# A change to a kernel

A Trainium2 kernel in Tile. Each change is traced through the code before it is run; then its result is given, and at the end why.

## The inputs

From the reference program:

~~~python
D_MODEL = 1024
BATCH = 1
SEQ = 512
DEPTH = 2
HEAD_DIM = 64
EPS = 1e-6
NEG_INF = -1e30
A_HEADS = 8
A_BRANCHES = ((128, 1), (512, 4), (2048, 16))
T5_BUCKETS = 32
T5_MAX_DIST = 1024
B_HEADS = 8
B_Q_RANK = 768
B_KV_RANK = 256
B_NOPE = 64
B_ROPE = 32
B_V = 64
ROPE_BASE = 10000.0
ATTN_BLOCK = 128
C_GROUPS = 8
C_GROUP_W = 64
C_CHUNK = 128
C_WIDTH = C_GROUPS * C_GROUP_W
D_HEADS = 8
GRID_W = 64
NA_ROWS = 8
NA_COLS = 16
FFN_HIDDEN = -(-8 * D_MODEL // (3 * 256)) * 256
A_WIDTH = A_HEADS * HEAD_DIM
D_WIDTH = D_HEADS * HEAD_DIM
EVEN_IN = 3 * A_WIDTH + B_Q_RANK + B_KV_RANK + B_ROPE
EVEN_MIX = A_WIDTH + B_HEADS * B_V
ODD_IN = 2 * C_WIDTH + 3 * D_WIDTH
ODD_MIX = C_WIDTH + D_WIDTH
N_EVEN = (DEPTH + 1) // 2
N_ODD = DEPTH // 2
DEPTH_2 = 1
HEAD_SIZE = 64
D_RWKV = D_MODEL
N_HEADS_RWKV = D_RWKV // HEAD_SIZE
DECAY_RANK = 64
AAA_RANK = 64
GATE_RANK = 128
VRES_RANK = 32
D_CONV = D_MODEL
CONV_WIDTH = 31
D_FF = 4 * D_MODEL
RMS_EPS = 1e-6
LN_EPS = 1e-5
DEPTH_3 = 1
def setup_inputs(seed=0):
    out = dict(first_inputs(seed))
    for name, value in second_inputs(seed + 1).items():
        if name != "x":
            out[name + "_2"] = value
    for name, value in third_inputs(seed + 2).items():
        if name != "x":
            out[name + "_3"] = value
    return out
def setup_inputs(seed=0):
    import zlib
    import numpy as np
    out = dict(_drawn_inputs(seed))
    spreads = {}
    factors = {'w_decay_up_2': 5.265,
     'k_k_2': 2.712,
     'gn_gain_2': 4.637,
     'gn_bias_2': 8.0,
     'conv_b_2': 8.0,
     'conv_ln_gain_2': 4.426,
     'conv_ln_bias_2': 8.0,
     'rel_bias_3': 6.65,
     'norm_mix_g_3': 3.576,
     'm_conv_w_3': 3.237,
     'm_conv_b_3': 200.0,
     'm_norm_g_3': 27.861,
     'da_lambda_3': 8.0,
     'da_norm_g_3': 25.915,
     'norm_ffn_g_3': 4.461,
     'ffn_conv_b_3': 4.79,
     'norm_ple_g_3': 200.0,
     'w_ple_gate_3': 28.744,
     'norm_final_g_3': 24.369,
     'p_3': 8.0,
     'w_ple_3': 8.0}
    for name, (base, spread) in spreads.items():
        noise = np.random.default_rng([zlib.crc32(name.encode()), seed]).standard_normal(out[name].shape)
        drawn = base * np.exp(spread * noise) if base else spread * noise
        out[name] = __import__('jax').numpy.asarray(drawn.astype(out[name].dtype))
    for name, factor in factors.items():
        out[name] = (out[name] * factor).astype(out[name].dtype)
    return out
~~~

## The kernel

This version passes the check below. Parts that the changes do not touch are left out, as marked.

~~~python
import math
from contextlib import ExitStack
import numpy as np
import concourse.bass as bass
import concourse.tile as tile
from concourse import mybir
F32 = mybir.dt.float32
F32R = mybir.dt.float32r
I32 = mybir.dt.int32
AF = mybir.ActivationFunctionType
ALU = mybir.AluOpType
AX = mybir.AxisListType
PSUM = bass.MemoryType.PSUM
T = 512
NB = 4
BIG = 1.0e30
LAST = (2, 2)
def fr(ap):
    return ap.bitcast(F32)
class Prog:
    def __init__(self, tc, ctx, a, dbg=None):
# ... lines 22 to 24 left out
        self.cp = pool("const", bufs=1)
        self.xp = pool("resid", bufs=1)
        self.hp = pool("acts", bufs=1)
        self.wp = pool("weights", bufs=2)
        self.sp = pool("small", bufs=2)
# ... lines 30 to 34 left out
        self.x = [self.xp.tile([128, T], F32, name=f"x{c}") for c in range(8)]
        self.ident = self.cp.tile([128, 128], F32, name="ident")
        nc.scalar.dma_start(out=self.ident, in_=a["k_ident"])
# ... lines 38 to 43 stand in the diff
        self.ptags, self.palias, self.pp_ = tags, alias, p
    def ps(self, kind, name):
        tag = self.palias.get(kind, kind)
        return self.pp_.tile([128, T], F32, tag=tag, name=name, bufs=self.ptags[tag])
    def tmp(self, name, parts=128):
        return self.sp.tile([parts, T], F32, tag="tmp", name=name, bufs=3)
    def sq(self, name):
        return self.sp.tile([128, T], F32, tag="sq", name=name, bufs=2)
    def dump(self, name, ap_or_fn):
        if self.dbg is not None and name in self.dbg:
            ap_or_fn(self.dbg[name])
    def params(self, group, items):
# ... lines 56 to 58 left out
        out = self.cp.tile([128, nt * 128], F32, name=f"par_{group}")
        stages = [self.tmp(f"parst_{group}{i}")[:, 0:128] for i in range(nt)]
# ... lines 61 to 80 left out
    def wsplit(self, n, width, loads, perm=None):
        nc = self.nc
        m = max(1, 512 // width)
        parts = []
        with self.tc.high_priority():
            raw = self.wp.tile([128, n, width], F32, tag="raw", name="raw")
            for dst, src in loads:
                nc.sync.dma_start(out=dst(raw), in_=src)
            for k in range(0, n, m):
                r = raw[:, k:min(n, k + m), :]
                hi = self.wp.tile([128, min(m, n - k), width], F32R, tag="whi", name="whi", bufs=4)
                lo = self.wp.tile([128, min(m, n - k), width], F32R, tag="wlo", name="wlo", bufs=4)
# ... lines 93 to 101 stand in the diff
        first = nc.tensor.matmul(ps, lhsT=whi, rhs=xhi, start=start, stop=False)
        nc.tensor.matmul(ps, lhsT=whi, rhs=xlo, start=False, stop=False)
        nc.tensor.matmul(ps, lhsT=wlo, rhs=xhi, start=False, stop=stop)
        return first
    def issue_after(self, ins, earlier):
        self.tc.add_manual_dep(ins.ins, earlier.ins.name,
                               mybir.DependencyInfo(mybir.DependencyClass.NoSync, mybir.DependencyReason.DATA),
                               reason="issue order")
    def queue_after_sum(self, ins, k):
# ... lines 111 to 132 stand in the diff
                        hi, lo = w_of(k)
                        i = self.mm3(pss[mi][0:w, :], hi[:, off:off + w], lo[:, off:off + w], xh, xl,
                                     k0 + k == 0, k0 + k == nk - 1)
                        self.queue_after_sum(i, k0 + k)
            self.last_mm = i
            for mi, (tid, off, w) in enumerate(tiles):
                evac(tid, pss[mi][0:w, :])
    def gemm_tm(self, W, kbase, act, c0, width, evac):
        nk = len(act)
        pss = [self.pg.tile([128, T], F32, tag="g", name="psg") for _ in range(NB)]
        for k0 in range(0, nk, 2):
            n = min(2, nk - k0)
            w_of = self.slab(W, kbase + k0, n, [(c0, width)])
            for b in range(NB):
                for k in range(n):
                    xh, xl = act[k0 + k]
                    s = slice(b * 128, (b + 1) * 128)
                    hi, lo = w_of(k)
                    i = self.mm3(pss[b][:, 0:width], xh[:, s], xl[:, s], hi, lo,
                                 k0 + k == 0, k0 + k == nk - 1)
                    self.queue_after_sum(i, k0 + k)
        for b in range(NB):
            evac(b, pss[b][:, 0:width])
    def hbuf(self, c, pool=None, tag="h"):
        pool = pool or self.hp
        return (pool.tile([128, T], F32R, tag=f"{tag}hi{c}", name=f"{tag}hi{c}"),
                pool.tile([128, T], F32R, tag=f"{tag}lo{c}", name=f"{tag}lo{c}"))
    def split(self, t, c, pool=None, tag="h", gain=None):
        nc = self.nc
        hi, lo = self.hbuf(c, pool, tag)
        if gain is None:
            nc.scalar.copy(hi, t)
            nc.vector.tensor_tensor(out=lo, in0=t, in1=fr(hi), op=ALU.subtract)
        else:
            nc.scalar.activation(out=hi, in_=t, func=AF.Copy, scale=gain)
            self.split_ins = nc.vector.scalar_tensor_tensor(out=lo, in0=t, scalar=gain, in1=fr(hi), op0=ALU.mult, op1=ALU.subtract)
        return hi, lo
    def sqadd(self, ss, t, c, scale=1.0):
        nc = self.nc
        if c == 0:
            nc.scalar.activation(out=ss, in_=t, func=AF.Square, scale=scale)
        else:
            sq = self.sq("sq")
            nc.scalar.activation(out=sq, in_=t, func=AF.Square, scale=scale)
            (nc.gpsimd if c < 4 else nc.vector).tensor_tensor(out=ss, in0=ss, in1=sq, op=ALU.add)
    def sumsq(self, tiles, scale=None, before=None):
        ss = self.sp.tile([128, T], F32, tag="ss", name="ss")
# ... lines 180 to 184 left out
        for c, t in enumerate(tiles):
            sc = scale(c) if scale else 1.0
            if c < n - 1:
                self.sqadd(ss, t, c, scale=sc)
            else:
                self.nc.scalar.activation(out=last, in_=t, func=AF.Square, scale=sc)
        return [ss, last]
    def colsum(self, sss, after=None):
# ... lines 193 to 202 stand in the diff
    def rsqrt_col(self, v, n=NB, st=""):
        nc = self.nc
        yi = self.sp.tile([128, n], I32, tag="rs_y" + st, name="rs_y")
# ... lines 206 to 217 left out
    def bcast(self, y, pool=None, tag="RSTD"):
# ... lines 219 to 222 left out
        nc.vector.tensor_tensor(out=yl, in0=y, in1=fr(yh), op=ALU.subtract)
        ps = self.ps("t", "ps_bc")
        for i, v in enumerate((yh, yl)):
            d = self.sp.tile([128, NB, 128], F32R, tag="sq", name="diag")
            nc.vector.tensor_tensor(out=d, in0=self.ident.unsqueeze(1).to_broadcast([128, NB, 128]),
                                    in1=fr(v).unsqueeze(2).to_broadcast([128, NB, 128]), op=ALU.mult)
            nc.tensor.matmul(ps, lhsT=self.ones_r, rhs=d.rearrange("p a b -> p (a b)"), start=i == 0, stop=i == 1)
        o = (pool or self.sp).tile([128, T], F32, tag=tag, name=tag, bufs=2)
        nc.scalar.copy(o, ps)
        return o
    def rstd(self, ss, n, eps, bc=True, after=None):
        nc = self.nc
        s = self.colsum(ss, after)
# ... lines 236 to 239 left out
    def norm_in(self, gain):
        act = {}
        def before(c):
            act[c] = self.split(self.x[c], c, gain=self.col(gain[0], gain[1] + c))
        ss = self.sumsq(self.x, before=before)
        act = [act[c] for c in range(8)]
        y, R = self.rstd(ss, 1024, 1e-6)
        self.norm_ins = self.sum_ins
        return act, y, R
    def resid(self, tid, ps):
        self.nc.vector.tensor_tensor(out=self.x[tid], in0=self.x[tid], in1=ps, op=ALU.add)
    def load_x(self, src):
        nc = self.nc
        with self.tc.tile_pool(name="xload", bufs=1) as p:
            xt = [p.tile([128, 1024], F32, name=f"xt{b}") for b in range(NB)]
            with self.tc.high_priority():
                for b in range(NB):
                    nc.sync.dma_start(out=xt[b], in_=src[b * 128:(b + 1) * 128, :])
            for c in range(8):
                ps = self.ps("st"[c % 2], "ps_x")
                for b in range(NB):
                    nc.tensor.transpose(ps[:, b * 128:(b + 1) * 128], xt[b][:, c * 128:(c + 1) * 128], self.ident)
                if c % 2:
                    nc.scalar.copy(self.x[c], ps)
                else:
                    nc.vector.tensor_copy(self.x[c], ps)
def fm_groups(c0, n, per=4, last=()):
    out, m = [], 0
    sizes = [per] * ((n - sum(last)) // per) + list(last)
# ... lines 269 to 272 left out
class Block1:
# ... lines 274 to 277 left out
    def attend(self, scores, bias, vt, odd, po):
        nc = self.nc
        PT = self.app.tile([128, NB, T], F32, tag="PT", name="PT", bufs=2)
        for qb in range(NB):
# ... lines 282 to 302 left out
            if qb % 2:
                nc.scalar.copy(dv, sv)
            else:
                nc.vector.tensor_copy(dv, sv)
        s = slice(64 * odd, 64 * odd + 64)
# ... lines 308 to 311 left out
        def f(b, ps, c0=0):
            nc.scalar.activation(out=v[:, b, c0:c0 + ps.shape[-1]], in_=ps, func=AF.Copy, scale=y[:, b:b + 1])
        return f
    def toeplitz_table(self, tab, onehot, add, nh, name):
# ... lines 316 to 320 left out
        for c in range(0, n, T):
            w = min(T, n - c)
            oh, ad, o = self.tmp("oh")[0:32, 0:w], self.tmp("ad")[0:nh, 0:w], self.tmp("o")[0:nh, 0:w]
# ... lines 324 to 327 left out
            nc.vector.scalar_tensor_tensor(out=o, in0=ps[0:nh, 0:w], scalar=-1.0, in1=ad, op0=ALU.mult, op1=ALU.subtract)
# ... lines 329 to 335 left out
    def toeplitz(self, d, h, base, width, tag):
        t = self.app.tile([128, width], F32, tag=tag, name=tag, bufs=2)
        row = d[h, 0:1, 0:1]
        n = d.shape[-1]
        self.nc.gpsimd.dma_start(out=t, in_=bass.AP(tensor=row.tensor, offset=row.offset + base,
                                                    ap=[[n - 1, 128], [1, width]]))
        return t
    def layer0(self):
        nc, a, tc = self.nc, self.a, self.tc
        with ExitStack() as st:
            self.attn_pools(st)
# ... lines 347 to 356 stand in the diff
            for h in range(8):
                nc.gpsimd.memset(qz[h][(64 if h % 2 == 0 else 0):(128 if h % 2 == 0 else 64), :], 0.0)
            def ev_q(m, ps):
                for e in range(2):
                    s = slice(64 * e, 64 * e + 64)
# ... lines 362 to 365 left out
            self.gemm_fm(W, 0, act, fm_groups(0, 4), ev_q)
            self.gemm_fm(W, 0, act, fm_groups(512, 4), ev_k)
            tabA = self.toeplitz_table(a["t5_bias"], a["k_ohA"], a["k_logA"], 8, "tabA")
            self.gemm_tm(W, 0, act, 1024, 512, self.evac_v(v, y))
            ssq = self.sp.tile([128, T], F32, tag="ss", name="ssq")
            sskv = self.sp.tile([128, T], F32, tag="ss", name="sskv")
            cq, kpe = {}, {}
            def ev_c(m, ps):
                if m == 8:
                    t = self.tmp("kpe")
                    nc.vector.tensor_tensor(out=t[64:96, :], in0=ps, in1=R[0:32, :], op=ALU.mult)
                    kpe[0] = self.rope(t[64:96, :], CR[64:96, :], SR[64:96, :])
                    return
                t = self.tmp("cq")
                nc.vector.tensor_tensor(out=t, in0=ps, in1=R, op=ALU.mult)
                if m < 6:
                    cq[m] = self.split(t, m, ap, "c", self.col("ev_q_gain", m))
                    self.sqadd(ssq, t, m)
                else:
                    cq[m] = self.split(t, m, ap, "c", self.col("ev_kv_gain", m - 6))
                    self.sqadd(sskv, t, m - 6)
            gr = fm_groups(1536, 8)
            gr.append(([(2560, 32)], [(8, 0, 32)]))
            self.gemm_fm(W, 0, act, gr, ev_c)
# ... lines 390 to 400 stand in the diff
                def sc(qb, ps, h=h):
                    nc.tensor.matmul(ps, lhsT=qz[h][:, qb * 128:(qb + 1) * 128], rhs=kt[h // 2], start=True, stop=True)
                if h % 2 == 0:
                    po = self.ps("o", "ps_pv")
                self.attend(sc, lambda qb: Th[:, 384 - 128 * qb:896 - 128 * qb], lambda kb, h=h: v[:, kb, h * 64:h * 64 + 64], h % 2, po)
                if h % 2:
# ... lines 407 to 425 stand in the diff
                kh[h] = ap.tile([96, T], F32, tag=f"k{h}", name=f"mk{h}")
                nc.scalar.copy(kh[h][64:96, :], kpe[0])
# ... lines 428 to 435 stand in the diff
                    for k in range(2):
                        self.mm3(ps, *[w[:, j * 128:(j + 1) * 128] for w in w_of(k)], *ckv[k], k == 0, k == 1)
                    for e in range(2):
                        s = slice(64 * e, 64 * e + 64)
                        nc.vector.tensor_tensor(out=kh[g * 4 + j * 2 + e][0:64, :], in0=ps[s, :], in1=Rkv[s, :], op=ALU.mult)
                for b in range(NB):
                    ps = self.pg.tile([128, T], F32, tag="g", name="psg")
                    s = slice(b * 128, (b + 1) * 128)
                    for k in range(2):
                        self.mm3(ps[:, 0:256], ckv[k][0][:, s], ckv[k][1][:, s], *[w[:, 256:512] for w in w_of(k)], k == 0, k == 1)
                    ev2(b, ps[:, 0:256], g * 256)
            with self.tc.high_priority(offset=self.fill_offset):
                self.gemm_fm(a["ev_w_out"][0], 0, [mix[i] for i in range(4)], fm_groups(0, 8), self.resid)
            for h in range(8):
                def sc(qb, ps, h=h):
                    nc.tensor.matmul(ps, lhsT=qh[h][:, qb * 128:(qb + 1) * 128], rhs=kh[h], start=True, stop=True)
# ... lines 452 to 454 left out
                if h % 2:
                    mix[4 + h // 2] = self.split(po, 4 + h // 2)
            self.dump("b_out", lambda d: [nc.sync.dma_start(out=d[i], in_=fr(mix[4 + i][0])) for i in range(4)])
            self.gemm_fm(a["ev_w_out"][0], 4, [mix[4 + i] for i in range(4)], fm_groups(0, 8, last=LAST), self.resid)
    def rope(self, t, C, S):
        nc = self.nc
        sw = self.tmp("kswap")[64:96, :]
        nc.vector.stream_shuffle(sw, t, mask=[(i + 16) % 32 for i in range(32)])
        nc.vector.tensor_tensor(out=sw, in0=sw, in1=S, op=ALU.mult)
        o = self.ap.tile([96, T], F32, name="kper")[64:96, :]
        nc.vector.tensor_tensor(out=o, in0=t, in1=C, op=ALU.mult)
        nc.vector.tensor_tensor(out=o, in0=o, in1=sw, op=ALU.add)
        return o
    def ffn_swiglu(self, layer, extra=None):
# ... lines 469 to 471 left out
        with self.tc.tile_pool(name="ffn", bufs=1) as fp:
            if extra is not None:
                extra = extra(fp)
            for c0, n in ((0, 12), (12, 10)):
                hid = {}
                part = {}
                def ev(tid, ps):
                    kind, c = tid
                    t = fp.tile([128, T], F32, tag="ff" + kind, name="ff" + kind, bufs=3)
                    nc.vector.tensor_tensor(out=t, in0=ps, in1=R, op=ALU.mult)
                    if kind == "g":
# ... lines 483 to 486 left out
                    else:
                        nc.gpsimd.tensor_tensor(out=t, in0=t, in1=part[c], op=ALU.mult)
                        hid[c] = self.split(t, c, fp, "hid")
                groups = []
                for c in range(0, n, 2):
                    f = (c0 + c) * 128
                    groups.append(([(f, 256), (2816 + f, 256)],
                                   [(("g", c), 0, 128), (("g", c + 1), 128, 128), (("u", c), 256, 128), (("u", c + 1), 384, 128)]))
                self.gemm_fm(Wgu, 0, act, groups, ev)
                self.gemm_fm(Wd, c0, [hid[c] for c in range(n)], fm_groups(0, 8, last=LAST if c0 else ()), self.resid)
    def layer1(self):
# ... lines 498 to 508 left out
        with ExitStack() as st:
# ... lines 510 to 512 left out
            W = a["od_w_in"][0]
# ... lines 514 to 517 left out
            mask = ap.tile([128, 3, 256], F32, name="mask")
            nc.scalar.dma_start(out=mask, in_=a["k_maskNA"])
# ... lines 520 to 534 left out
            self.gemm_tm(W, 0, act, 512, 512, ev_vs)
# ... lines 536 to 558 left out
            perm = lambda t: t.rearrange("p (i b c) -> p i b c", b=4, c=16)
# ... lines 560 to 593 left out
            for h in range(8):
# ... lines 595 to 632 left out
                if h % 2:
                    c = 4 + h // 2
                    hi, lo = self.hbuf(c)
                    nc.scalar.copy(perm(hi), permo(po))
                    nc.vector.tensor_tensor(out=perm(lo), in0=permo(po), in1=fr(perm(hi)), op=ALU.subtract)
                    mix[c] = (hi, lo)
            self.dump("d_out", lambda d: [nc.sync.dma_start(out=d[i], in_=fr(mix[4 + i][0])) for i in range(4)])
            self.gemm_fm(a["od_w_out"][0], 4, [mix[4 + i] for i in range(4)], fm_groups(0, 8, last=LAST), self.resid)
class Block2:
    def ada(self, pool):
        nc, a = self.nc, self.a
        c = self.cp.tile([128, 8], F32, name="c_act")
        nc.scalar.activation(out=c, in_=self.col("c_2", 0, 8), func=AF.Silu)
        self.mod = self.cp.tile([128, 48], F32, name="mod")
        for g in range(6):
# ... lines 648 to 662 left out
            gs = slice(g * 8, g * 8 + 8)
            nc.vector.tensor_tensor(out=self.mod[:, gs], in0=self.mod[:, gs], in1=self.col("ada_b_2", g * 8, 8), op=ALU.add)
            yield
    def modulated(self, R, A, sh):
        nc = self.nc
        act = []
        for c in range(8):
            t = self.tmp("h")
            hi, lo = self.hbuf(c)
            nc.vector.scalar_tensor_tensor(out=t, in0=self.x[c], scalar=A[:, c:c + 1], in1=R, op0=ALU.mult, op1=ALU.mult)
            nc.scalar.activation(out=hi, in_=t, func=AF.Identity, bias=sh[:, c:c + 1])
            self.split_ins = nc.vector.scalar_tensor_tensor(out=lo, in0=t, scalar=sh[:, c:c + 1], in1=fr(hi),
                                                            op0=ALU.add, op1=ALU.subtract)
            act.append((hi, lo))
        return act
    def double_norm(self, gain, eps1, eps2):
        nc = self.nc
        gq = self.sp.tile([128, 8, 2], F32, tag="gq", name="gq", bufs=1)
        nc.vector.tensor_copy(gq[:, :, 0], self.ones[:, 0:8])
# ... lines 682 to 686 left out
        ps = self.ps("s", "ps_sum2")
        with self.tc.high_priority():
            for c in range(8):
                sq = self.tmp("sqn")
                nc.scalar.activation(out=sq, in_=self.x[c], func=AF.Square)
                for b in range(NB):
                    first = c == 0 and b == 0
                    nc.tensor.matmul(ps[:, 0:8] if first else ps[:, b * 2:b * 2 + 2],
                                     lhsT=sq[:, b * 128:(b + 1) * 128], rhs=gq0 if first else gq[:, c, :],
                                     start=first, stop=c == 7 and b == NB - 1)
# ... lines 697 to 707 left out
    def block2(self, R12, y1):
        nc, a, tc = self.nc, self.a, self.tc
        W = a["w_in_2"][0]
# ... lines 711 to 719 left out
        with ExitStack() as st:
# ... lines 721 to 728 left out
            rp = rst.enter_context(tc.tile_pool(name="rwkv", bufs=1))
# ... lines 730 to 733 left out
                                    op0=ALU.mult, op1=ALU.add)
            self.nka = rp.tile([128, 8], F32, name="nka")
            nc.vector.tensor_scalar(out=self.nka, in0=self.col("k_a_2", 0, 8), scalar1=-1.0, scalar2=None, op0=ALU.mult)
# ... lines 737 to 744 stand in the diff
                    nc.gpsimd.memset(alo[0:64, :], 0.0)
                    nc.scalar.copy(alo[64:128, :], xs[64:128, :])
                    low["w"], low["a"] = tw, alo
# ... lines 748 to 750 left out
            self.gemm_fm(W, 0, act, [([(3072, 256)], [(0, 0, 128), (1, 128, 128)])], ev_low)
# ... lines 752 to 758 left out
            self.zC = rp.tile([128, 2, 8, 32], F32, name="zC")
            self.zT = rp.tile([128, 8, 64], F32, name="zT")
            nc.gpsimd.memset(self.zC, 0.0)
# ... lines 762 to 768 stand in the diff
            actm = {}
            def wide_out(ks, last=()):
                gm = self.mod[:, 16:24]
                def res(tid, ps):
                    x = self.x[tid]
                    if last:
                        self.x[tid] = self.xp.tile([128, T], F32, tag=f"x{tid}", name=f"xr{tid}")
                    nc.vector.scalar_tensor_tensor(out=self.x[tid], in0=ps, scalar=gm[:, tid:tid + 1], in1=x,
                                                   op0=ALU.mult, op1=ALU.add)
                self.gemm_fm(a["w_out_2"][0], ks[0], [actm[k] for k in ks], fm_groups(0, 8, last=last), res)
            def y_buf(c):
# ... lines 780 to 783 left out
                if c < 5:
                    t = rp.tile([128, 2, T], F32R, tag=("ar", "KB", "VU")[c - 2], name="ya", bufs=2)
                    return t[:, 0, :], t[:, 1, :]
                tag, n = ("rot", 6) if c < 7 else ("ct", 2)
                return [rp.tile([128, T], F32R, tag=tag, name="ya", bufs=n) for _ in range(2)]
            def y_glo():
# ... lines 790 to 792 left out
                nc.scalar.copy(low["glo"][0], gl)
                nc.vector.tensor_tensor(out=low["glo"][1], in0=gl, in1=fr(low["glo"][0]), op=ALU.subtract)
            def y_gate(c0, n):
                glo = low["glo"]
                w_of = self.slab(a["w_gate_up_2"][0], 0, 1, [(c0 * 128, n * 128)])
                for c in range(c0, c0 + n):
                    ps = self.pg.tile([128, T], F32, tag="g", name="psg")
                    s = slice((c - c0) * 128, (c - c0 + 1) * 128)
                    self.mm3(ps, *[w[:, s] for w in w_of(0)], glo[0], glo[1], True, True)
                    gt = self.tmp("gt")
                    nc.sync.dma_start(out=gt, in_=g_d[c])
                    yt = low["y7"]
                    if c < 7:
                        yt = self.tmp("yt")
                        nc.sync.dma_start(out=yt, in_=y_d[c])
                    nc.vector.scalar_tensor_tensor(out=gt, in0=yt, scalar=self.col("gn_bias_2", c), in1=gt,
                                                   op0=ALU.add, op1=ALU.mult)
                    nc.vector.tensor_tensor(out=gt, in0=gt, in1=ps, op=ALU.mult)
                    hi, lo = y_buf(c)
                    nc.scalar.copy(hi, gt)
                    nc.vector.tensor_tensor(out=lo, in0=gt, in1=fr(hi), op=ALU.subtract)
# ... lines 814 to 829 stand in the diff
                        self.conv_tiles(W, act, int(f[1]), int(f[2]), z)
                    elif f[0] == "g":
                        self.gate_tiles(W, act, int(f[1]), int(f[2]), g_d)
                    elif f[0] == "m":
                        for c in range(int(f[1]), int(f[1]) + int(f[2])):
                            gt = self.tmp("gz")
                            nc.sync.dma_start(out=gt, in_=g_d[8 + c])
                            nc.gpsimd.tensor_tensor(out=z[c], in0=z[c], in1=gt, op=ALU.mult)
                    elif f[0] == "h":
                        self.gate_tiles(W, act, 8 + int(f[1]), int(f[2]), g_d)
                    elif f[0] == "z":
                        self.gate_tiles(W, act, 8 + int(f[1]), int(f[2]), None, z)
# ... lines 842 to 851 stand in the diff
            self.rwkv_invert(P)
            for f in order[0].split():
                filler(f)
            for p in range(8):
                low["y7"] = self.rwkv_steps(P, y_d)
                if p < 7:
                    P = self.rwkv_prep(W, act, p + 1, low)
                    self.rwkv_invert(P)
# ... lines 860 to 867 stand in the diff
        pp = self.rp.tile([128, T + 1], F32, tag="pp", name="pp", bufs=1)
        nc.gpsimd.memset(pp[:, 0:1], 0.0)
        nc.scalar.activation(out=pp[:, 1:T + 1], in_=ps, func=AF.Copy, scale=self.col("mu_shift_2", mcol))
# ... lines 871 to 874 left out
        return self.rp.tile([128, T], F32, tag="rot", name=name, bufs=6)
# ... lines 876 to 878 left out
    def rwkv_prep(self, W, act, p, low):
        nc, a, tc, rp = self.nc, self.a, self.tc, self.rp
# ... lines 881 to 883 left out
        cs = slice(p * 128, (p + 1) * 128)
# ... lines 885 to 891 left out
        ps = self.psp("ps_w")
# ... lines 893 to 897 left out
        ps = self.psp("ps_a")
        nc.tensor.matmul(ps, lhsT=WA, rhs=low["a"], start=True, stop=True)
        at = self.rot("a")
        nc.scalar.activation(out=at, in_=ps, func=AF.Sigmoid, bias=self.col("a0_2", p))
        ps = self.psp("ps_cum")
# ... lines 903 to 905 left out
        E = rp.tile([128, 8, 65], F32, tag="E", name="E")
        nc.gpsimd.memset(E[:, :, 0:1], 1.0)
        nc.scalar.activation(out=E[:, :, 1:65], in_=c8(ps), func=AF.Exp)
# ... lines 909 to 911 left out
        nc.vector.tensor_copy(GC, E[:, :, 64])
        def ev(tid, ps):
            got[tid] = self.shift(ps, {"r": 0, "k": 8, "v": 16}[tid] + p, self.rot("xs_" + tid))
        self.gemm_fm(W, 0, act, [([(p * 128, 128), (1024 + p * 128, 128), (2048 + p * 128, 128)],
# ... lines 916 to 921 left out
        ps = self.psp("ps_kn")
# ... lines 923 to 932 left out
        nc.scalar.copy(c8(sq), y8.unsqueeze(2).to_broadcast([128, 8, 64]))
        ps = self.psp("ps_kt")
# ... lines 935 to 938 left out
        nc.vector.scalar_tensor_tensor(out=ar[:, :, 0, :], in0=c8(kk), scalar=-1.0, in1=E[:, :, 0:64],
                                       op0=ALU.mult, op1=ALU.mult)
        nc.vector.tensor_tensor(out=ar[:, :, 1, :], in0=c8(r), in1=E[:, :, 1:65], op=ALU.mult)
        nc.gpsimd.tensor_tensor(out=kk, in0=kk, in1=at, op=ALU.mult)
        kE = rp.tile([128, 8, 128], F32, tag="kE", name="kE")
        nc.vector.tensor_tensor(out=kE[:, :, 0:64], in0=c8(k), in1=c8(Ei), op=ALU.mult)
        nc.vector.tensor_tensor(out=kE[:, :, 64:128], in0=c8(kk), in1=c8(Ei), op=ALU.mult)
        MLR = rp.tile([128, 2, 8, 2, 64], F32, tag="MLR", name="MLR", bufs=2)
        ML, MR = MLR[:, :, :, 0, :], MLR[:, :, :, 1, :]
        for e in range(2):
            es = slice(64 * e, 64 * e + 64)
            kz = self.zK[e]
            nc.scalar.copy(kz[es], kE[es])
# ... lines 952 to 962 left out
        nc.gpsimd.tensor_tensor(out=kE, in0=kE, in1=GC.unsqueeze(2).to_broadcast([128, 8, 128]), op=ALU.mult)
        KB = rp.tile([128, 8, 128], F32, tag="KB", name="KB", bufs=2)
        for c0 in (0, 4):
            ps = self.psp("ps_kb")
            for c in range(4):
                nc.tensor.transpose(ps[:, c * 128:(c + 1) * 128], kE[:, c0 + c, :], self.ident)
# ... lines 969 to 977 left out
        ps = self.psp("ps_bon")
        nc.tensor.matmul(ps, lhsT=self.bones, rhs=t, start=True, stop=True)
# ... lines 980 to 985 left out
        nc, tc, rp, p = self.nc, self.tc, self.rp, P["p"]
# ... lines 987 to 1038 left out
        ps = self.ps("i", "ps_D")
# ... lines 1040 to 1043 left out
        ps = self.ps("i", "ps_T")
# ... lines 1045 to 1051 left out
        ps = self.ps("i", "ps_X")
# ... lines 1053 to 1061 left out
        nc, rp, p = self.nc, self.rp, P["p"]
# ... lines 1063 to 1107 left out
        ps = self.ps("y", "ps_yt")
# ... lines 1109 to 1116 left out
    def conv_tiles(self, W, act, c, n, z):
        nc, rp = self.nc, self.rp
        sg = {}
        def ev(tid, ps):
            kind, i = tid
# ... lines 1122 to 1136 left out
                self.zsum = self.sp.tile([128, T], F32, tag="ss", name="zs")
# ... lines 1138 to 1146 left out
    def gate_tiles(self, W, act, g, n, g_d, z=None):
# ... lines 1148 to 1157 left out
    def conv_mean(self, z):
        nc = self.nc
        m = self.sp.tile([128, NB], F32, tag="rs_v", name="zm")
        nc.vector.tensor_scalar(out=m, in0=self.colsum(self.zsum, self.last_mm), scalar1=1.0 / 1024, scalar2=None, op0=ALU.mult)
        M = self.bcast(m)
        self.zsum = self.sp.tile([128, T], F32, tag="ss", name="zss")
        for c in range(8):
            nc.vector.tensor_tensor(out=z[c], in0=z[c], in1=M, op=ALU.subtract)
            self.sqadd(self.zsum, z[c], c)
    def conv_norm(self, z):
        nc = self.nc
        _, R = self.rstd(self.zsum, 1024, 1e-5, after=self.last_mm)
        for c in range(8):
            nc.vector.tensor_tensor(out=z[c], in0=z[c], in1=R, op=ALU.mult)
            nc.scalar.activation(out=z[c], in_=z[c], func=AF.Silu, scale=self.col("conv_ln_gain_2", c),
                                 bias=self.col("conv_ln_bias_2", c))
        self.dump("yb", lambda d: [nc.sync.dma_start(out=d[i], in_=z[i]) for i in range(8)])
# ... lines 1175 to 1195 left out
class Block3:
# ... lines 1197 to 1210 left out
    def conv_taps(self, ps, R, name, wcol, bcol, taps, out, bufs=2):
# ... lines 1212 to 1218 left out
    def block3_mix(self):
        nc, a, tc = self.nc, self.a, self.tc
        W = a["w_in_3"][0]
# ... lines 1222 to 1340 left out
        ps = self.ps("s", "ps_cs")
# ... lines 1342 to 1457 left out
    def ffn_conv(self):
        nc, a = self.nc, self.a
        act, y, R = self.norm_in(("norm_ffn_g_3", 0))
        with self.tc.tile_pool(name="ffn3", bufs=1) as fp:
            self.qp = fp
            for c0, n in ((0, 12), (12, 10)):
                hid = {}
                part = {}
                def ev(tid, ps):
                    kind, c = tid
# ... lines 1468 to 1476 left out
                groups = []
# ... lines 1478 to 1654 left out
~~~

## The check

Each version is built for the chip and then run in the instruction-level simulator with its race detector on. The run must end, and the outputs must be finite and agree with the reference within bounds. A version can fail by a data race, a semaphore race, a deadlock, NaN or inf, wrong values, a read of memory that it has not written, or a refusal by the build. The simulator fills memory that was never written with NaN and refuses most reads of bytes that still belong to an earlier tile. Tile gives a tile its slot at its first write; tiles of one tag take their slots in the order in which the code first writes them, while other ready work may be reordered; a deadlock over slots is found when the kernel is built.

## Change 1, to the kernel above

~~~diff
--- before.py
+++ after.py
@@ -38,6 +38,9 @@
         self.ones_r = self.cp.tile([128, 128], F32R, name="ones")
         nc.vector.tensor_scalar(out=self.ones_r, in0=self.ident, scalar1=0.0, scalar2=1.0, op0=ALU.mult, op1=ALU.add)
         self.ones = fr(self.ones_r)
+        self.one_z = self.cp.tile([128, 8], F32, name="one_z")
+        nc.vector.memset(self.one_z, 0.0)
+        nc.vector.memset(self.one_z[:, 0:2], 1.0)
         self.pcol = {}
     def psum_phase(self, st, tags, alias):
         p = st.enter_context(self.tc.tile_pool(name="psx", bufs=1, space=PSUM))
@@ -93,9 +96,9 @@
                 parts.append((hi, lo))
                 eng = nc.gpsimd if self.lo_on[self.n_slab % len(self.lo_on)] == "p" else nc.vector
                 self.n_slab += 1
-                ri, oi = perm or (lambda t: t, lambda t: t)
-                nc.scalar.copy(oi(hi), ri(r))
-                eng.tensor_tensor(out=oi(lo), in0=ri(r), in1=fr(oi(hi)), op=ALU.subtract)
+                for ri, oi in perm or [(lambda t: t, lambda t: t)]:
+                    nc.scalar.copy(oi(hi), ri(r))
+                    eng.tensor_tensor(out=oi(lo), in0=ri(r), in1=fr(oi(hi)), op=ALU.subtract)
         return lambda k: [t[:, k % m, :] for t in parts[k // m]]
     def mm3(self, ps, whi, wlo, xhi, xlo, start, stop):
         nc = self.nc
@@ -111,22 +114,22 @@
         if self.norm_ins is not None and k == self.norm_k:
             self.issue_after(ins, self.norm_ins)
             self.norm_ins = None
-    def slab(self, W, k0, n, ranges):
+    def slab(self, W, k0, n, ranges, perm=None):
         width = sum(w for _, w in ranges)
         loads, off = [], 0
         for c0, w in ranges:
             loads.append((lambda t, off=off, w=w: t[:, :, off:off + w],
                           W[k0 * 128:(k0 + n) * 128, c0:c0 + w].rearrange("(k p) n -> p k n", p=128)))
             off += w
-        return self.wsplit(n, width, loads)
-    def gemm_fm(self, W, kbase, act, groups, evac):
+        return self.wsplit(n, width, loads, perm)
+    def gemm_fm(self, W, kbase, act, groups, evac, perm=None):
         nk = len(act)
         for ranges, tiles in groups:
             pss = [self.pg.tile([128, T], F32, tag="g", name="psg") for _ in tiles]
             step = 2 * (T // sum(w for _, w in ranges)) if len(tiles) < 3 else 2
             for k0 in range(0, nk, step):
                 n = min(step, nk - k0)
-                w_of = self.slab(W, kbase + k0, n, ranges)
+                w_of = self.slab(W, kbase + k0, n, ranges, perm)
                 for mi, (_, off, w) in enumerate(tiles):
                     for k in range(n):
                         xh, xl = act[k0 + k]
@@ -193,10 +196,13 @@
         nc = self.nc
         sss = sss if isinstance(sss, list) else [sss]
         ps = self.ps("s", "ps_sum")
-        for b in range(NB):
-            for i, ss in enumerate(sss):
-                self.sum_ins = nc.tensor.matmul(ps[:, b * 2:b * 2 + 2], lhsT=ss[:, b * 128:(b + 1) * 128],
-                                                rhs=self.ones[:, 0:2], start=i == 0, stop=i == len(sss) - 1)
+        for i, ss in enumerate(sss):
+            for b in range(NB):
+                first = i == 0 and b == 0
+                self.sum_ins = nc.tensor.matmul(ps[:, 0:8] if first else ps[:, b * 2:b * 2 + 2],
+                                                lhsT=ss[:, b * 128:(b + 1) * 128],
+                                                rhs=self.one_z if first else self.ones[:, 0:2],
+                                                start=first, stop=i == len(sss) - 1 and b == NB - 1)
                 if after is not None:
                     self.issue_after(self.sum_ins, after)
         return ps[:, 0:8].rearrange("p (b c) -> p b c", c=2)[:, :, 0]
@@ -347,10 +353,11 @@
             ap = self.ap
             act, y, R = self.norm_in(("norm_mix", 0))
             W = a["ev_w_in"][0]
-            CR = ap.tile([96, T], F32, name="CR")
-            SR = ap.tile([96, T], F32, name="SR")
-            nc.scalar.dma_start(out=CR[64:96, :], in_=a["k_ropeC"])
-            nc.scalar.dma_start(out=SR[64:96, :], in_=a["k_ropeS"])
+            CR = ap.tile([128, T], F32, name="CR")
+            SR = ap.tile([128, T], F32, name="SR")
+            for t, n in ((CR, "k_ropeC"), (SR, "k_ropeS")):
+                nc.scalar.dma_start(out=t, in_=bass.AP(tensor=a[n].tensor, offset=a[n].offset,
+                                                       ap=[[0, 4]] + [list(x) for x in a[n].ap]))
             qz = [ap.tile([128, T], F32, name=f"q{h}") for h in range(8)]
             kt = [ap.tile([128, T], F32, name=f"k{h}") for h in range(4)]
             v = ap.tile([128, NB, T], F32, tag="v", name="v")
@@ -390,11 +397,9 @@
             yq, Rq = self.rstd(ssq, 768, 1e-6)
             ykv, Rkv = self.rstd(sskv, 256, 1e-6)
             sc96 = -(96 ** -0.5)
-            nc.vector.tensor_scalar(out=CR[0:64, :], in0=Rq[0:64, :], scalar1=sc96, scalar2=None, op0=ALU.mult)
-            nc.vector.scalar_tensor_tensor(out=CR[64:96, :], in0=Rq[64:96, :], scalar=sc96, in1=CR[64:96, :],
-                                           op0=ALU.mult, op1=ALU.mult)
-            nc.vector.scalar_tensor_tensor(out=SR[64:96, :], in0=Rq[64:96, :], scalar=sc96, in1=SR[64:96, :],
-                                           op0=ALU.mult, op1=ALU.mult)
+            nc.vector.tensor_scalar(out=Rq, in0=Rq, scalar1=sc96, scalar2=None, op0=ALU.mult)
+            for t in (CR, SR):
+                nc.vector.tensor_tensor(out=t, in0=t, in1=Rq, op=ALU.mult)
             mix = {}
             for h in range(8):
                 Th = self.toeplitz(tabA, h, 127, 896, "toep")
@@ -407,19 +412,31 @@
                     mix[h // 2] = self.split(po, h // 2)
             self.dump("a_out", lambda d: [nc.sync.dma_start(out=d[i], in_=fr(mix[i][0])) for i in range(4)])
             qh, kh = {}, {}
-            def ev_uq(h, ps):
-                q = ap.tile([96, T], F32, tag=f"q{h}", name=f"mq{h}")
-                nc.vector.tensor_tensor(out=q, in0=ps, in1=CR, op=ALU.mult)
-                sh = self.tmp("rsh", 96)
-                nc.vector.tensor_copy(sh[64:96, :], ps[64:96, :])
-                sw = self.tmp("rsw", 96)
-                nc.vector.stream_shuffle(sw[64:96, :], sh[64:96, :], mask=[(i + 16) % 32 for i in range(32)])
-                nc.gpsimd.tensor_tensor(out=sw[64:96, :], in0=sw[64:96, :], in1=SR[64:96, :], op=ALU.mult)
-                nc.gpsimd.tensor_tensor(out=q[64:96, :], in0=q[64:96, :], in1=sw[64:96, :], op=ALU.add)
-                qh[h] = q
+            def ev_uq(tid, ps):
+                kind, h0 = tid
+                if kind == "n":
+                    for e in range(2):
+                        s = slice(64 * e, 64 * e + 64)
+                        q = qh[h0 + e] = ap.tile([96, T], F32, tag=f"q{h0 + e}", name=f"mq{h0 + e}")
+                        nc.vector.tensor_tensor(out=q[0:64, :], in0=ps[s, :], in1=Rq[s, :], op=ALU.mult)
+                    return
+                sh = self.tmp("rsh")
+                nc.scalar.copy(sh, ps)
+                t = self.tmp("rt")
+                nc.vector.tensor_tensor(out=t, in0=ps, in1=CR, op=ALU.mult)
+                sw = self.tmp("rsw")
+                nc.vector.stream_shuffle(sw, sh, mask=[(i + 16) % 32 for i in range(32)])
+                nc.vector.tensor_tensor(out=sw, in0=sw, in1=SR, op=ALU.mult)
+                nc.vector.tensor_tensor(out=t, in0=t, in1=sw, op=ALU.add)
+                for j in range(4):
+                    nc.scalar.copy(qh[h0 + j][64:96, :], t[32 * j:32 * j + 32, :])
             Wq = a["ev_w_uq"][0]
+            heads = lambda t: t.rearrange("p k (h d) -> p k h d", d=96)
+            permq = [(lambda t: heads(t)[:, 0, :, 0:64], lambda t: t[:, 0, 0:256].rearrange("p (h d) -> p h d", d=64)),
+                     (lambda t: heads(t)[:, 0, :, 64:96], lambda t: t[:, 0, 256:384].rearrange("p (h d) -> p h d", d=32))]
             self.gemm_fm(Wq, 0, [cq[i] for i in range(6)],
-                         [([(g * 384, 384)], [(g * 4 + i, i * 96, 96) for i in range(4)]) for g in range(2)], ev_uq)
+                         [([(g * 384, 384)], [(("n", g * 4), 0, 128), (("n", g * 4 + 2), 128, 128), (("r", g * 4), 256, 128)])
+                          for g in range(2)], ev_uq, permq)
             v2 = ap.tile([128, NB, T], F32, tag="v", name="v2")
             ev2 = self.evac_v(v2, ykv)
             for h in range(8):
@@ -428,8 +445,8 @@
             Wkv = a["ev_w_ukv"][0]
             ckv = [cq[6], cq[7]]
             for g in range(2):
-                perm = (lambda t: t[:, 0, :].rearrange("p (h s d) -> p s h d", s=2, d=64),
-                        lambda t: t[:, 0, :].rearrange("p (s h d) -> p s h d", s=2, d=64))
+                perm = [(lambda t: t[:, 0, :].rearrange("p (h s d) -> p s h d", s=2, d=64),
+                         lambda t: t[:, 0, :].rearrange("p (s h d) -> p s h d", s=2, d=64))]
                 w_of = self.wsplit(2, T, [(lambda t: t, Wkv[:, g * 512:(g + 1) * 512].rearrange("(k p) n -> p k n", p=128))], perm)
                 for j in range(2):
                     ps = self.pg.tile([128, T], F32, tag="g", name="psg")
@@ -737,8 +754,8 @@
             def ev_low(m, ps):
                 xs = self.shift(ps, 24 + m, self.tmp("xs_low"))
                 if m == 0:
-                    tw = rp.tile([128, T], F32, name="tw")
-                    alo = rp.tile([128, T], F32, name="alo")
+                    tw = rp.tile([128, T], F32, tag="tw", name="tw")
+                    alo = rp.tile([128, T], F32, tag="alo", name="alo")
                     nc.scalar.activation(out=tw[0:64, :], in_=xs[0:64, :], func=AF.Tanh)
                     nc.gpsimd.memset(tw[64:128, :], 0.0)
                     nc.gpsimd.memset(tw[64:65, :], 1.0)
@@ -762,7 +779,7 @@
             nc.gpsimd.memset(self.zT, 0.0)
             self.zV = [rp.tile([128, 128], F32, name=f"zV{i}") for i in range(2)]
             self.zD = [rp.tile([128, 8, 64], F32, name=f"zD{i}") for i in range(2)]
-            self.zK = [rp.tile([128, 8, 128], F32, name=f"zK{i}") for i in range(2)]
+            self.zK = [rp.tile([128, 8, 128], F32, tag=f"zK{i}", name=f"zK{i}") for i in range(2)]
             for t in self.zV + self.zD + self.zK:
                 nc.gpsimd.memset(t, 0.0)
             z = [self.xp.tile([128, T], F32, tag=f"x{c}", name=f"z{c}") for c in range(8)]
@@ -814,16 +831,16 @@
                     actm[c] = (hi, lo)
             def reload_x():
                 for c in range(8):
-                    self.x[c] = self.hp.tile([128, T], F32, tag=f"hlo{c}", name=f"xt{c}")
+                    if c < 4:
+                        if c % 2 == 0:
+                            xt = rp.tile([128, 2, T], F32, tag=f"zK{c // 2}", name="xt")
+                        self.x[c] = xt[:, c % 2, :]
+                    else:
+                        self.x[c] = rp.tile([128, T], F32, tag=("tw", "alo", "E", "kE")[c - 4], name="xt")
                     nc.sync.dma_start(out=self.x[c], in_=x_d[c])
             def split_z():
                 for c in range(8):
-                    hi = self.hp.tile([128, T], F32R, tag=f"hhi{c}", name="zhi")
-                    lo = (self.xp.tile([128, T], F32R, tag=f"x{c - 1}", name="zlo") if c
-                          else self.sp.tile([128, T], F32R, tag="ss", name="zlo"))
-                    nc.scalar.copy(hi, z[c])
-                    nc.vector.tensor_tensor(out=lo, in0=z[c], in1=fr(hi), op=ALU.subtract)
-                    actm[8 + c] = hi, lo
+                    actm[8 + c] = self.split(z[c], c)
             def filler(f):
                 with tc.high_priority(offset=self.fill_offset):
                     if f[0] == "c":
@@ -842,10 +859,10 @@
                     elif f[0] == "l":
                         self.last_mm = None
                     else:
-                        {"n": lambda: self.conv_mean(z), "n2": lambda: self.conv_norm(z), "x": reload_x, "w": lambda: (split_z(), wide_out(range(8, 16))),
+                        {"n": lambda: self.conv_mean(z), "n2": lambda: self.conv_norm(z), "x": reload_x, "s": split_z, "w": lambda: wide_out(range(8, 16), LAST),
                          "ya": lambda: (y_glo(), y_gate(0, 4)), "yb": lambda: y_gate(4, 3),
-                         "yw": lambda: wide_out(range(7))}[f]()
-            order = ["c01", "c12 g01", "c31 g11", "c41", "c51 g22", "c62 g42", "g61 h01", "g71 n h12 h32 h53 x ya n2 m08 yb", "yw w"]
+                         "y7": lambda: (y_gate(7, 1), wide_out([7])), "yw": lambda: wide_out(range(7))}[f]()
+            order = ["c01", "c12 g01", "c31 g11", "c41", "c51 g22", "c62 g42", "g61 h01", "g71 n h12 h32 h53 x ya n2 m08 yb s", "yw y7 w"]
             self.lo_on = "vpp"
             self.n_psp = 0
             P = self.rwkv_prep(W, act, 0, low)
@@ -860,8 +877,6 @@
                 for f in order[p + 1].split():
                     filler(f)
             self.lo_on = "v"
-            y_gate(7, 1)
-            wide_out([7], LAST)
             rst.close()
     def shift(self, ps, mcol, out):
         nc = self.nc
~~~

### Trace

1. The hunks in order, without judgement.
 - Init: `one_z`, [128,8] F32 in `const`, memset to 0, then columns 0:2 to 1.
 - `wsplit`: `perm` becomes a list of (read view, write view) pairs.
 - `slab` and `gemm_fm`: an optional `perm` is passed down.
 - `colsum`: loop order swapped; one start per bank, whose first matmul is 8 columns wide with `one_z`.
 - `layer0`: `CR`/`SR` become [128,T], loaded with a fourfold repeat. `Rq` is scaled in place and both tables are multiplied by it.
 - `ev_uq`: tiles ("n",h0) and ("r",h0), a permuted weight, three `tmp` tiles.
 - `perm` for `w_ukv` is wrapped in a list.
 - `rwkv` pool: explicit tags `tw`, `alo`, `zK0`, `zK1`.
 - `reload_x` uses slots zK0, zK1, tw, alo, E, kE. `split_z` uses `split` in `hp`.
 - Order: "s" ends entry 7, entry 8 is "yw y7 w", and LAST moves to "w".

2. `one_z`. The second memset overlaps the first, so they are ordered. It is written in the constructor before any `colsum`. It adds 32 bytes per partition.

3. `colsum`, two tiles. Trip i=0,b=0: `ps[:, 0:8]`, start=True, rhs `one_z`: columns 0:2 get the sum of block 0, columns 2:8 get 0. Trip i=0,b=1: columns 2:4, start=False, adds to 0. Trip i=1,b=0: columns 0:2, `ones[:, 0:2]`, start=False, adds the second tile. Last trip i=1,b=3: columns 6:8, stop=True. Could a start clear another group's bits? The Trainium skill's PSUM page says a start clears the whole bank over the written quadrants; only one start exists now, and it sets the bits of all eight columns. Could a later matmul run ahead of it? Each later output overlaps 0:8, so it depends on the first, and matmuls complete in program order. The single-tile call from `conv_mean` has first at b=0 and stop at b=3. The returned view picks columns 0,2,4,6, all written. Closed. `sum_ins` is still the last matmul.

4. `wsplit`. With no perm the list has one identity pair, as before. For `w_ukv`, width 512 gives m=1 and one pair, the same views. Is a tuple still passed somewhere? The printed callers with a perm, for `w_ukv` and with `permq`, pass lists; `slab` defaults to None.

5. `permq`. Width 384 gives m = 512//384 = 1, so `r` is [128,1,384]. `heads(t)` is [128,1,4,96]. The first pair reads [128,4,64] and writes `t[:, 0, 0:256]` as [128,4,64]. The second reads [128,4,32] and writes columns 256:384 as [128,4,32]. 256+128 = 384, so every column of `hi` and `lo` is written before matmuls read them. Columns 0:128 hold the nope parts of heads 4g and 4g+1, 128:256 those of 4g+2 and 4g+3, 256:384 the rope parts by head. The three tile offsets match. `len(tiles)` is 3, so step = 2: trips k0=0,2,4 over six activations, start at k=0 and stop at k=5.

6. `CR` and `SR` loads. The source pattern is [0,4], then the table's row and column dims: repeat, row, column, so destination partition 32j+i gets table row i. A source may repeat, by the DMA page, and the destination is contiguous by partition. 4*32 = 128 rows of 512 elements on both sides. Is the differing rank (three dims against two) refused by the builder? The Trainium skill does not say, and nothing printed refuses it; element counts and traversal order agree. The outer source count of 4 limits engines, which is speed only. Rows 64:96 still hold the table for `rope`, which runs in `ev_c` before the scaling; that write after read is tracked.

7. Scaling. `Rq` becomes sc96*Rq, then `CR` and `SR` are multiplied by it. Formerly rows 0:64 of `CR` were sc96*Rq, and rows 64:96 carried the same factor times the table. The new nope path uses `Rq[s, :]`, giving sc96*Rq; the rope path uses the scaled `CR`. `Rq` is a broadcast down partitions, so block j sees the right token factors. Is `Rq` alive until `ev_uq`? Tag RSTD has 2 slots: R, Rq, then Rkv in R's slot. R's last read is in `ev_c`, before Rkv. The printed code allocates no further RSTD before `Rq` and `Rkv` are finished; parts of `attend` are left out.

8. `ev_uq` "n". e=1: out `q[0:64]`, inputs `ps[64:128]` and `Rq[64:128]`. One input is PSUM and one SBUF, so the two-SBUF quadrant hazard does not arise. "n" for h0 and h0+2 comes before "r", so `qh[h0..h0+3]` all exist when "r" writes rows 64:96.

9. `ev_uq` "r". `sh`, `t`, `sw` take all three `tmp` slots. None is requested a fourth time before they end, so no slot cycle: group g=1 reuses them after the copies of g=0. The shuffle rotates by 16 within 32 lanes; each 32-partition group holds one head, so the 32-entry mask gives the same permutation in each. This stays inside each quadrant. `sw*SR` and `t+sw` have all SBUF inputs starting at partition 0. The ScalarE copies move 32 partitions from 32j to 64, one input each. Rows 0:64 and 64:96 of `q` are both written before the scores read them.

10. `reload_x` in entry 7. It runs at p=6, after `rwkv_prep(7)` and `rwkv_invert`, before `rwkv_steps(7)`. Sizes: [128,8,128] = 1024 = 2*512, so `xt` fits; E has 520 elements ≥ 512; kE 1024; tw and alo 512. For c=0 `xt` is taken in zK0 and c=1 uses its second half; c=2 and 3 use zK1. The printed readers of tw, alo, zK, E and kE are in `rwkv_prep`, and `GC` is copied out of E. Does `rwkv_steps` read zK? Much of its body is left out; the printed part shows no such read. No later prep allocates E or kE, so no cycle shows.

11. `split_z` in entry 7. `hbuf(c)` takes hhi{c}/hlo{c}, holding `act`. The last printed uses of `act` are prep 7 and the gates of "h53", both earlier in the order, and x no longer sits in hlo. `z` is final after "m08", which precedes "s". Does `y_buf(0)` or `y_buf(1)` sit in hhi and stay live to "yw"? If so "s" would wait on "yw" written after it. Lines 780 to 783 are left out; the printed cases c≥2 all use `rwkv` tags, so no finding follows. `low["glo"]` could not have been in hhi: the passing code wrote hhi in "w" and read glo afterwards.

12. Dispatch. "s" matches none of c, g, m, h, z, l and reaches the dict, as do "y7", "yw" and "w". `order` has 9 entries, and p=7 reads `order[8]` after `low["y7"]` is assigned by `rwkv_steps(7)`. "y7" then writes `actm[7]` in the `ct` slots, and `wide_out([7])` reads it.

13. Residual chain. "yw" adds k 0..6 and "y7" adds 7, in place in the borrowed slots. "w" with LAST adds 8..15 and writes `xr{tid}` in tag x{tid}. Those slots held `z`, whose last reads are in "s". `fm_groups(0, 8, last=(2,2))` gives 4+2+2, so every tid is moved once, before `rst.close()`. Each weight row group 0..15 is used exactly once. Using "vpp" there puts some SBUF-only subtractions on GpSimd, which is legal.

14. Weighing. The riskiest new access is the reuse of zK, tw, alo, E and kE for x while `rwkv_steps(7)` is still to come, closed as far as printed by `for p in range(8)` with `if p < 7`, which ends all preps first. Behind it come the unprinted homes of `y_buf(0)` and `y_buf(1)`, and the three-dim DMA source. No printed line yields a fault, so the forecast is a pass with that residue of doubt.

Verdict before the run: it passes the check (chance of passing: 80 in 100).

### Result

The version passed the check.

## Why change 1 passed

A near version deadlocked:

~~~text
DeadlockException: Deadlock detected!
Tile xr0_17685 (needed by I-17686, InstTensorScalarPtr from kernel.py::776) is waiting for a slot of tag 'x0' of pool 'resid' (bufs=1); all of that tag's slots are held by zlo_17518.
Tile xr1_17687 (needed by I-17688, InstTensorScalarPtr from kernel.py::776) is waiting for a slot of tag 'x1' of pool 'resid' (bufs=1); all of that tag's slots are held by zlo_17522.
Tile xr2_17689 (needed by I-17690, InstTensorScalarPtr from kernel.py::776) is waiting for a slot of tag 'x2' of pool 'resid' (bufs=1); all of that tag's slots are held by zlo_17526.
[cut]
~~~

From that version to this one (the hunks that bear on the fault; 12 others are left out):

~~~diff
--- before.py
+++ after.py
@@ -815,14 +832,14 @@
             def reload_x():
                 for c in range(8):
-                    self.x[c] = self.hp.tile([128, T], F32, tag=f"hlo{c}", name=f"xt{c}")
+                    if c < 4:
+                        if c % 2 == 0:
+                            xt = rp.tile([128, 2, T], F32, tag=f"zK{c // 2}", name="xt")
+                        self.x[c] = xt[:, c % 2, :]
+                    else:
+                        self.x[c] = rp.tile([128, T], F32, tag=("tw", "alo", "E", "kE")[c - 4], name="xt")
                     nc.sync.dma_start(out=self.x[c], in_=x_d[c])
             def split_z():
                 for c in range(8):
-                    hi = self.hp.tile([128, T], F32R, tag=f"hhi{c}", name="zhi")
-                    lo = (self.xp.tile([128, T], F32R, tag=f"x{c - 1}", name="zlo") if c
-                          else self.sp.tile([128, T], F32R, tag="ss", name="zlo"))
-                    nc.scalar.copy(hi, z[c])
-                    nc.vector.tensor_tensor(out=lo, in0=z[c], in1=fr(hi), op=ALU.subtract)
-                    actm[8 + c] = hi, lo
+                    actm[8 + c] = self.split(z[c], c)
             def filler(f):
                 with tc.high_priority(offset=self.fill_offset):
@@ -845,6 +862,6 @@
                         {"n": lambda: self.conv_mean(z), "n2": lambda: self.conv_norm(z), "x": reload_x, "s": split_z, "w": lambda: wide_out(range(8, 16), LAST),
                          "ya": lambda: (y_glo(), y_gate(0, 4)), "yb": lambda: y_gate(4, 3),
-                         "y7": lambda: y_gate(7, 1), "yw": lambda: wide_out(range(8))}[f]()
-            order = ["c01", "c12 g01", "c31 g11", "c41", "c51 g22", "c62 g42", "g61 h01", "g71 n h12 h32 h53 x ya n2 m08 yb", "y7 yw s w"]
+                         "y7": lambda: (y_gate(7, 1), wide_out([7])), "yw": lambda: wide_out(range(7))}[f]()
+            order = ["c01", "c12 g01", "c31 g11", "c41", "c51 g22", "c62 g42", "g61 h01", "g71 n h12 h32 h53 x ya n2 m08 yb s", "yw y7 w"]
             self.lo_on = "vpp"
             self.n_psp = 0
~~~

The rule, from the section on the check and the message, is that a tile gets its slot at its first write, and a `bufs=1` tag serves one tile at a time. The change puts `LAST` on the "w" call, so `res` first writes `xr{tid}` in tag `x{tid}` while later groups still have matmuls to issue.

The near version did the same, but its `split_z` put `zlo` of c=1 to 7 in `x0` to `x6`. Every output group of "w" reads all eight low parts. `xr0`, written in the first group's evacuation, therefore waits for `zlo_17518`, which the two later groups still read. Those groups need PSUM tiles; the call has 8 output tiles against 8 banks shared with other tags, so the blocked evacuations likely keep them from running. The `pg` count is left out.

Here `actm[8 + c] = self.split(z[c], c)` puts both halves in `hhi{c}`/`hlo{c}`, and the `x{c}` slots hold only `z`, last read in "s". That needs x out of `hlo{c}`, which `reload_x` does with `zK0`, `zK1`, `tw`, `alo`, `E` and `kE`. Otherwise the low halves would wait for an x read only by later calls (not run).

In the kernel before the change, `zlo` stood in the same slots, but `LAST` belonged to `wide_out([7], LAST)`, issued after "w".

On a chip. No chip run of this version is shown, and a pass in the simulator leaves that open.

The trace in hindsight. The forecast was right. Step 13 decided it: the slots of `xr{tid}` held `z`, "whose last reads are in" the split; step 11 added that x had left `hlo`. Neither followed what a low half in `x{c}` would do, and step 14 ranked the `rwkv` slot reuse first. The recounts hold: 520 and 1024 elements against 512, groups 4+2+2, nine order entries, `order[8]` at p=7. The pass settles for the build and simulator the repeated DMA source (step 6), slot reuse beside the unprinted body of `rwkv_steps` (step 10), and the unprinted homes of `y_buf(0)` and `y_buf(1)` (step 11). Steps 7, 10 and 11 rested partly on left-out lines.

To carry over. When the tiles of a residual sum move to new slots inside a grouped product, check that no operand which the later groups still read occupies those slots, and that the old residual does not occupy the slots the operands need.
